# RMS-norm statistics moved to token columns, with the row spread deferred to first use, and the surrounding value-projection steps re-interleaved

A Trainium2 kernel in Tile, reviewed for correctness before it was run.

## The reference

~~~python
import math
import jax
import jax.numpy as jnp
from jax import lax
import numpy as np
D_MODEL = 1024
BATCH = 1
SEQ = 512
DEPTH = 1
CTX_LEN = 256
GRID_W = 64
N_HEADS = 8
HEAD_DIM = 64
V_DIM = 2 * HEAD_DIM
QK_WIDTH = N_HEADS * 2 * HEAD_DIM
ATTN_WIDTH = N_HEADS * V_DIM
POOL_WINDOWS = (2, 4, 8, 16)
POOL_GROUPS = len(POOL_WINDOWS)
POOL_GROUP_DIM = 128
POOL_WIDTH = POOL_GROUPS * POOL_GROUP_DIM
N_BRANCH = 2
D_FF = 2816
ROPE_BASE = 10000.0
ROPE_AXIS_DIM = HEAD_DIM // 2
Q_BLOCK = 128
N_MOD = 9
EPS = 1e-6
Q_OFF = 0
K_OFF = Q_OFF + QK_WIDTH
V_OFF = K_OFF + QK_WIDTH
P_OFF = V_OFF + ATTN_WIDTH
G_OFF = P_OFF + POOL_WIDTH
IN_COLS = G_OFF + N_BRANCH * D_MODEL
kernel_name = "hybrid_diffattn_pool_macaron_dit"
def rms_norm(x, g):
    xf = x.astype(jnp.float32)
    y = xf * lax.rsqrt(jnp.mean(xf * xf, axis=-1, keepdims=True) + EPS)
    return (y * g.astype(jnp.float32)).astype(x.dtype)
def modulate(h, shift, scale):
    return h * (1 + scale) + shift
def swiglu(h, w_gu, w_down):
    a, b = jnp.split(h @ w_gu, 2, axis=-1)
    return (jax.nn.silu(a) * b) @ w_down
def rope_1d(x, pos):
    half = ROPE_AXIS_DIM // 2
    freqs = ROPE_BASE ** (-jnp.arange(half, dtype=jnp.float32) / half)
    ang = pos.astype(jnp.float32)[:, None] * freqs[None, :]
    cos = jnp.cos(ang)[None, :, None, None, :].astype(x.dtype)
    sin = jnp.sin(ang)[None, :, None, None, :].astype(x.dtype)
    x1, x2 = x[..., :half], x[..., half:]
    return jnp.concatenate([x1 * cos - x2 * sin, x2 * cos + x1 * sin], axis=-1)
def rope_2d(x, row_ids, col_ids):
    return jnp.concatenate([rope_1d(x[..., :ROPE_AXIS_DIM], row_ids),
                            rope_1d(x[..., ROPE_AXIS_DIM:], col_ids)], axis=-1)
def split_qk(z):
    return z.reshape(z.shape[0], z.shape[1], N_HEADS, 2, HEAD_DIM)
def split_v(z):
    return z.reshape(z.shape[0], z.shape[1], N_HEADS, V_DIM)
def diff_attn_block(q, k, v, lam):
    s = jnp.einsum("bqhcd,bkhcd->bhcqk", q, k).astype(jnp.float32) * (HEAD_DIM ** -0.5)
    p = jax.nn.softmax(s, axis=-1)
    p = p[:, :, 0] - lam * p[:, :, 1]
    return jnp.einsum("bhqk,bkhe->bqhe", p.astype(v.dtype), v)
def diff_attn_post(o, g_subln, lam_init):
    b, l = o.shape[0], o.shape[1]
    return (rms_norm(o, g_subln) * (1.0 - lam_init)).reshape(b, l, ATTN_WIDTH)
def pool_mix(u, w_pool, pool_scale):
    b, l, _ = u.shape
    t = jnp.arange(l)
    outs = []
    for g, w in enumerate(POOL_WINDOWS):
        ug = u[..., g * POOL_GROUP_DIM:(g + 1) * POOL_GROUP_DIM].astype(jnp.float32)
        cs = jnp.concatenate([jnp.zeros((b, 1, POOL_GROUP_DIM), jnp.float32),
                              jnp.cumsum(ug, axis=1)], axis=1)
        lo = jnp.clip(t - w // 2, 0, l)
        hi = jnp.clip(t + w - w // 2, 0, l)
        mean = (cs[:, hi] - cs[:, lo]) / (hi - lo).astype(jnp.float32)[None, :, None]
        pooled = (mean - ug).astype(u.dtype)
        outs.append(pooled @ w_pool[g])
    return jnp.concatenate(outs, axis=-1) * pool_scale
def branch_merge(attn, pool, gates, w_branch_attn, w_branch_pool, w_out):
    g_attn, g_pool = jnp.split(gates, N_BRANCH, axis=-1)
    y = jax.nn.sigmoid(g_attn) * (attn @ w_branch_attn) + jax.nn.sigmoid(g_pool) * (pool @ w_branch_pool)
    return y @ w_out
def setup_inputs(seed: int = 0) -> dict:
    key = jax.random.key(seed)
    ks = jax.random.split(key, 21)
    def nrm(k, shape, s):
        return jax.random.normal(k, shape, jnp.float32) * s
    return {
        "x": nrm(ks[0], (BATCH, SEQ, D_MODEL), 1.0),
        "c": nrm(ks[1], (BATCH, D_MODEL), 1.0),
        "ctx": nrm(ks[2], (BATCH, CTX_LEN, D_MODEL), 1.0),
        "c_ctx": nrm(ks[3], (D_MODEL,), 1.0),
        "w_mod": nrm(ks[4], (DEPTH, D_MODEL, N_MOD * D_MODEL), 0.5 * D_MODEL ** -0.5),
        "b_mod": nrm(ks[5], (DEPTH, N_MOD * D_MODEL), 0.01),
        "g_norm": 1.0 + nrm(ks[6], (DEPTH, 3, D_MODEL), 0.02),
        "w_ffn_gu": nrm(ks[7], (DEPTH, 2, D_MODEL, 2 * D_FF), D_MODEL ** -0.5),
        "w_ffn_down": nrm(ks[8], (DEPTH, 2, D_FF, D_MODEL), D_FF ** -0.5),
        "w_in": nrm(ks[9], (DEPTH, D_MODEL, IN_COLS), D_MODEL ** -0.5),
        "lambda_q1": nrm(ks[10], (DEPTH, HEAD_DIM), 0.1),
        "lambda_k1": nrm(ks[11], (DEPTH, HEAD_DIM), 0.1),
        "lambda_q2": nrm(ks[12], (DEPTH, HEAD_DIM), 0.1),
        "lambda_k2": nrm(ks[13], (DEPTH, HEAD_DIM), 0.1),
        "g_subln": 1.0 + nrm(ks[14], (DEPTH, V_DIM), 0.02),
        "w_pool": nrm(ks[15], (DEPTH, POOL_GROUPS, POOL_GROUP_DIM, POOL_GROUP_DIM), POOL_GROUP_DIM ** -0.5),
        "pool_scale": 1.0 + nrm(ks[16], (DEPTH, POOL_WIDTH), 0.02),
        "w_branch_attn": nrm(ks[17], (DEPTH, ATTN_WIDTH, D_MODEL), ATTN_WIDTH ** -0.5),
        "w_branch_pool": nrm(ks[18], (DEPTH, POOL_WIDTH, D_MODEL), POOL_WIDTH ** -0.5),
        "w_out": nrm(ks[19], (DEPTH, D_MODEL, D_MODEL), D_MODEL ** -0.5),
        "g_final": 1.0 + nrm(ks[20], (D_MODEL,), 0.02),
    }
def reference(x, c, ctx, c_ctx, w_mod, b_mod, g_norm, w_ffn_gu, w_ffn_down, w_in,
              lambda_q1, lambda_k1, lambda_q2, lambda_k2, g_subln, w_pool, pool_scale,
              w_branch_attn, w_branch_pool, w_out, g_final):
    b, l, _ = x.shape
    rows = l // GRID_W
    row_ids = jnp.repeat(jnp.arange(rows), GRID_W)
    col_ids = jnp.tile(jnp.arange(GRID_W), rows)
    n_blocks = l // Q_BLOCK
    lat, cx = x, ctx
    for layer in range(DEPTH):
        last = layer == DEPTH - 1
        mod_lat = (jax.nn.silu(c) @ w_mod[layer] + b_mod[layer])[:, None, :]
        mod_ctx = (jax.nn.silu(c_ctx) @ w_mod[layer] + b_mod[layer])[None, None, :]
        ml = jnp.split(mod_lat, N_MOD, axis=-1)
        mc = jnp.split(mod_ctx, N_MOD, axis=-1)
        lat = lat + 0.5 * ml[2] * swiglu(modulate(rms_norm(lat, g_norm[layer, 0]), ml[0], ml[1]),
                                         w_ffn_gu[layer, 0], w_ffn_down[layer, 0])
        cx = cx + 0.5 * mc[2] * swiglu(modulate(rms_norm(cx, g_norm[layer, 0]), mc[0], mc[1]),
                                       w_ffn_gu[layer, 0], w_ffn_down[layer, 0])
        h_lat = modulate(rms_norm(lat, g_norm[layer, 1]), ml[3], ml[4])
        h_ctx = modulate(rms_norm(cx, g_norm[layer, 1]), mc[3], mc[4])
        proj_lat = h_lat @ w_in[layer]
        q_l = split_qk(proj_lat[..., Q_OFF:K_OFF])
        k_l = split_qk(proj_lat[..., K_OFF:V_OFF])
        v_l = split_v(proj_lat[..., V_OFF:P_OFF])
        u_l = proj_lat[..., P_OFF:G_OFF]
        gates_l = proj_lat[..., G_OFF:]
        if last:
            proj_ctx = h_ctx @ w_in[layer][:, K_OFF:P_OFF]
            k_c = split_qk(proj_ctx[..., :QK_WIDTH])
            v_c = split_v(proj_ctx[..., QK_WIDTH:])
        else:
            proj_ctx = h_ctx @ w_in[layer]
            q_c = split_qk(proj_ctx[..., Q_OFF:K_OFF])
            k_c = split_qk(proj_ctx[..., K_OFF:V_OFF])
            v_c = split_v(proj_ctx[..., V_OFF:P_OFF])
            u_c = proj_ctx[..., P_OFF:G_OFF]
            gates_c = proj_ctx[..., G_OFF:]
        q_l = rope_2d(q_l, row_ids, col_ids)
        k_l = rope_2d(k_l, row_ids, col_ids)
        k_all = jnp.concatenate([k_c, k_l], axis=1)
        v_all = jnp.concatenate([v_c, v_l], axis=1)
        lam_init = 0.8 - 0.6 * math.exp(-0.3 * layer)
        lam = (jnp.exp(jnp.sum(lambda_q1[layer].astype(jnp.float32) * lambda_k1[layer].astype(jnp.float32)))
               - jnp.exp(jnp.sum(lambda_q2[layer].astype(jnp.float32) * lambda_k2[layer].astype(jnp.float32)))
               + lam_init)
        q_blocks = jnp.moveaxis(q_l.reshape(b, n_blocks, Q_BLOCK, N_HEADS, 2, HEAD_DIM), 1, 0)
        o_blocks = lax.map(lambda qb: diff_attn_block(qb, k_all, v_all, lam), q_blocks)
        o_lat = jnp.moveaxis(o_blocks, 0, 1).reshape(b, l, N_HEADS, V_DIM)
        attn_lat = diff_attn_post(o_lat, g_subln[layer], lam_init)
        pool_lat = pool_mix(u_l, w_pool[layer], pool_scale[layer])
        lat = lat + ml[5] * branch_merge(attn_lat, pool_lat, gates_l, w_branch_attn[layer],
                                         w_branch_pool[layer], w_out[layer])
        if not last:
            attn_ctx = diff_attn_post(diff_attn_block(q_c, k_c, v_c, lam), g_subln[layer], lam_init)
            pool_ctx = pool_mix(u_c, w_pool[layer], pool_scale[layer])
            cx = cx + mc[5] * branch_merge(attn_ctx, pool_ctx, gates_c, w_branch_attn[layer],
                                           w_branch_pool[layer], w_out[layer])
            cx = cx + 0.5 * mc[8] * swiglu(modulate(rms_norm(cx, g_norm[layer, 2]), mc[6], mc[7]),
                                           w_ffn_gu[layer, 1], w_ffn_down[layer, 1])
        lat = lat + 0.5 * ml[8] * swiglu(modulate(rms_norm(lat, g_norm[layer, 2]), ml[6], ml[7]),
                                         w_ffn_gu[layer, 1], w_ffn_down[layer, 1])
    return rms_norm(lat, g_final)
_drawn_inputs = setup_inputs
def setup_inputs(seed=0):
    import zlib
    import numpy as np
    out = dict(_drawn_inputs(seed))
    spreads = {}
    factors = {'b_mod': 5.408,
     'g_norm': 8.0,
     'lambda_q1': 200.0,
     'lambda_k1': 2.924,
     'lambda_q2': 50.704,
     'lambda_k2': 26.168,
     'g_subln': 200.0,
     'pool_scale': 69.341,
     'g_final': 27.467}
    for name, (base, spread) in spreads.items():
        noise = np.random.default_rng([zlib.crc32(name.encode()), seed]).standard_normal(out[name].shape)
        drawn = base * np.exp(spread * noise) if base else spread * noise
        out[name] = jnp.asarray(drawn.astype(out[name].dtype))
    for name, factor in factors.items():
        out[name] = (out[name] * factor).astype(out[name].dtype)
    return out
~~~

## The kernel before

This version passed the check below.

Parts that the change does not touch are left out, as marked.

~~~python
from collections import deque
from contextlib import ExitStack
import numpy as np
import concourse.bass as bass
import concourse.tile as tile
from concourse import mybir
from concourse._compat import with_exitstack
F32 = mybir.dt.float32
F32R = mybir.dt.float32r
AF = mybir.ActivationFunctionType
ALU = mybir.AluOpType
AX = mybir.AxisListType
PSUM = bass.MemoryType.PSUM
P = 128
D = 1024
KT = D // P
SEQ = 512
CTX = 256
KEYS = SEQ + CTX
FF = 2816
NJ = FF // P
HEADS = 8
WINDOWS = (2, 4, 8, 16)
GRID_W = 64
EPS = 1e-6
OUT_SCALE = 0.8
CHUNKS = (4, 4, 4, 4, 2, 4)
ACT_CHUNKS = (2, 5, 8, 3, 4)
MOD_STEPS = (0, 1, 2, 1)
PLAIN1 = 4
PLAIN = 4
PARTS = 4
FILL_0, FILL_A, FILL_B, TAIL = 7.9, 2.8, 2.2, 2.0
Q_COL, K_COL, V_COL, U_COL, G_COL = 0, 1024, 2048, 3072, 3584
V_W = U_COL - V_COL
def shape_constants():
# ... lines 37 to 47 left out
    for g, w in enumerate(WINDOWS):
# ... lines 49 to 51 left out
        edge[g] = np.concatenate([r[:8], r[-8:]])
    edge = np.ascontiguousarray(np.broadcast_to(edge, (P,) + edge.shape))
    return {"rope": np.ascontiguousarray(cs.transpose(1, 0, 2)), "edge": edge,
            "ident": np.eye(P, dtype=np.float32)}
class Filler:
    def __init__(self):
        self.queue = deque()
        self.debt = 0.0
    def add(self, gen):
        self.queue.append(gen)
    def run(self, us):
        us += self.debt
        while us > 0 and self.queue:
            try:
                us -= next(self.queue[0])
            except StopIteration:
                self.queue.popleft()
        self.debt = us if self.queue else 0.0
    def finish(self, gen):
        while gen in self.queue:
            for _ in self.queue[0]:
                pass
            self.queue.popleft()
        self.debt = 0.0
@with_exitstack
def tile_layer(ctx: ExitStack, tc: tile.TileContext, a: dict, out: bass.AP):
    nc = tc.nc
    pool = lambda name, stack=ctx, **kw: stack.enter_context(
        tc.tile_pool(name=name, reuse_waits="tile", **kw))
    cst = pool("cst", bufs=1)
    wts = pool("wts", bufs=4)
    ring = {}
    latest = {}
    dr = ctx.enter_context(tc.tile_pool(name="dr", bufs=1, space=bass.MemoryType.DRAM))
    LAT, CX = 0, 1
    def f32(ap):
        return ap.bitcast(F32)
    def scratch(n=512):
        t = ring["tmp"].tile([P, 528], F32, name="tmp")
        return t[:, 0:n]
    def split(hi, lo, src, lo_engine=None):
        nc.scalar.activation(out=hi, in_=src, func=AF.Copy)
        (lo_engine or nc.vector).tensor_tensor(out=lo, in0=src, in1=f32(hi), op=ALU.subtract)
    def weights(src, lo_engine=None):
        _, k, n = src.shape
        raw = wts.tile([P, 1024], F32, name="w_raw", bufs=3)
        hi = wts.tile([P, 1024], F32R, name="w_hi")
        lo = wts.tile([P, 1024], F32R, name="w_lo")
        v = lambda t: t[:, 0:k * n].rearrange("p (k n) -> p k n", n=n)
        nc.sync.dma_start(out=v(raw), in_=src)
        split(hi[:, 0:k * n], lo[:, 0:k * n], raw[:, 0:k * n], lo_engine)
        return v(hi), v(lo)
    def mm3(outs, wh, wl, acts, start, stop):
        for o, (ah, al) in zip(outs, acts):
            nc.tensor.matmul(out=o, lhsT=wh, rhs=ah, start=start, stop=False)
            nc.tensor.matmul(out=o, lhsT=wh, rhs=al, start=False, stop=False)
        for o, (ah, al) in zip(outs, acts):
            latest["pe"] = nc.tensor.matmul(out=o, lhsT=wl, rhs=ah, start=False, stop=stop)
        return sum(o.shape[-1] for o in outs) * 3 / 2400.0
    ident = cst.tile([P, P], F32, name="ident")
    c_col, bm_col, gn_col, gf_col, pscale_col, sub_col, NV = 0, 16, 88, 112, 120, 124, 125
    vecs = cst.tile([P, NV], F32, name="vecs")
    nc.sync.dma_start(out=vecs, in_=a["vecs"])
    vec = lambda c: vecs[:, c:c + 1]
    ones = cst.tile([P, P], F32, name="ones")
    nc.vector.memset(ones, 1.0)
    mean_w = cst.tile([P, P], F32, name="mean_w")
    nc.vector.memset(mean_w, 1.0 / D)
    eps = cst.tile([P, 1], F32, name="eps")
    nc.vector.memset(eps, EPS)
    eps_o = cst.tile([P, 1], F32, name="eps_o")
    nc.vector.memset(eps_o, EPS * 2.0 ** -16)
    cond = cst.tile([P, KT, 32], F32, name="cond")
    nc.vector.memset(cond, 0.0)
    dummy = cst.tile([P, 1], F32, name="dummy")
# ... lines 127 to 129 left out
    def bank(n=512):
        t = psum["ring"].tile([P, 512], F32, name="ps")
        return t[:, 0:n]
    def table(func, after):
        nc.scalar.activation(out=dummy, in_=after[:, 0:1], func=func, scale=0.0, bias=eps)
    table(AF.Silu, eps)
    for s in range(2):
        nc.scalar.activation(out=cond[:, :, s], in_=vecs[:, c_col + 8 * s:c_col + 8 * s + 8], func=AF.Silu)
    gsub = cst.tile([P, 1], F32, name="gsub")
    nc.vector.tensor_scalar(out=gsub, in0=vec(sub_col), scalar1=OUT_SCALE * 2.0 ** -8, scalar2=None, op0=ALU.mult)
    edge = cst.tile([P, 4, 16], F32, name="edge")
    nlam = cst.tile([P, 1], F32, name="nlam")
    def lambdas():
        lrow = scratch(256).rearrange("p (a b) -> p a b", b=64)
        nc.sync.dma_start(out=lrow, in_=a["lams"].broadcast_to([P, 4, 64]))
        lp = scratch(128).rearrange("p (a b) -> p a b", b=64)
        nc.vector.tensor_tensor(out=lp, in0=lrow[:, 0::2, :], in1=lrow[:, 1::2, :], op=ALU.mult)
        ls = cst.tile([P, 2], F32, name="ls")
        nc.vector.tensor_reduce(out=ls, in_=lp, axis=AX.X, op=ALU.add)
        nc.scalar.activation(out=ls, in_=ls, func=AF.Exp)
        nc.vector.tensor_tensor(out=nlam, in0=ls[:, 1:2], in1=ls[:, 0:1], op=ALU.subtract)
        nc.vector.tensor_scalar(out=nlam, in0=nlam, scalar1=-0.2, scalar2=None, op0=ALU.add)
    mods = cst.tile([P, 72, 2], F32, name="mods")
    half = cst.tile([P, 48], F32, name="half")
    nc.vector.memset(half, 0.0)
    nc.vector.memset(half[:, 16:32], 1.0)
    class StartMods:
        def __init__(self, part):
            self.part, self.tiles = part, {}
        def load(self, kt):
            wm = sw.tile([P, 2, 4, W0], F32, name="wm")
# ... lines 161 to 163 left out
        def step(self, kt):
            if kt == 0:
                self.acc = ps_m.tile([P, 512], F32, name="acc")
            for j in range(4):
                nc.tensor.matmul(out=self.acc[32 * j:32 * j + 32, 0:W0], lhsT=cond[:, kt, :],
                                 rhs=self.tiles[kt][:, j, :], start=(kt == 0), stop=(kt == KT - 1))
        def finish(self):
            row = scratch(W0)
            nc.vector.tensor_copy(out=row, in_=self.acc[:, 0:W0])
            tp = bank(P)
            nc.tensor.transpose(out=tp, in_=row, identity=ident)
            b0 = 2 * self.part
            nc.vector.tensor_tensor(
# ... lines 177 to 180 left out
    class Mod:
        def __init__(self, i, pool_, streams):
            self.i, self.pool, self.streams = i, pool_, streams
        def step(self, kt):
            wm = self.pool.tile([P, D], F32, name="wm")
            nc.gpsimd.dma_start(out=wm, in_=a["wm"][self.i - 2, kt // 2, :, kt % 2])
            if kt == 0:
                self.acc = [self.pool.tile([P, D], F32, name="macc", bufs=2) for _ in self.streams]
# ... lines 189 to 194 left out
        def total(self):
            n, w = len(self.streams), D // 4
            ps = ps_m.tile([P, 512], F32, name="acc")[:, 0:w]
            for j in range(4):
                for s in range(n):
                    nc.tensor.matmul(out=ps[32 * j:32 * j + 32, :], lhsT=half[:, 16 - 16 * s:48 - 16 * s],
                                     rhs=self.acc[s][:, j * w:(j + 1) * w], start=(s == 0), stop=(s == n - 1))
            self.row = scratch(w)
            nc.scalar.activation(out=self.row, in_=ps, func=AF.Copy)
        def finish(self):
            n = len(self.streams)
            tp = bank(8 * n)
            for c in range(2):
                nc.tensor.matmul(out=tp[:, 4 * n * c:4 * n * (c + 1)], lhsT=self.row[:, c * P:(c + 1) * P],
                                 rhs=ident[:, 0::32 // n], start=True, stop=True)
            b = 8 * self.i
            nc.vector.tensor_tensor(
                out=mods[:, b:b + 8, 0:n].rearrange("p (l c) s -> p l c s", c=2),
                in0=tp.rearrange("p (c l s) -> p l c s", c=2, s=n),
                in1=vecs[:, bm_col + b:bm_col + b + 8].rearrange("p (l c) -> p l c", c=2).unsqueeze(3)
                .broadcast_to([P, 4, 2, n]), op=ALU.add)
    def mod(i, kt, s):
        return mods[:, 8 * i + kt, s:s + 1]
    def scale_vec(i, norm, kts=range(KT), ns=2):
        n = len(kts)
        t = mods[:, 8 * i + kts[0]:8 * i + kts[0] + n, 0:ns]
        g = vecs[:, gn_col + 8 * norm + kts[0]:gn_col + 8 * norm + kts[0] + n]
        nc.vector.scalar_tensor_tensor(out=t, in0=t, scalar=1.0, in1=g.unsqueeze(2).broadcast_to([P, n, ns]),
                                       op0=ALU.add, op1=ALU.mult)
    def gate_vec(i, ns=2):
        t = mods[:, 8 * i:8 * i + 8, 0:ns]
        nc.vector.tensor_scalar(out=t, in0=t, scalar1=0.5, scalar2=None, op0=ALU.mult)
    def square_acc(acc, x, first):
        if first:
            nc.scalar.activation(out=acc, in_=x, func=AF.Square)
        else:
            sq = scratch(x.shape[-1])
            nc.scalar.activation(out=sq, in_=x, func=AF.Square)
            nc.vector.tensor_tensor(out=acc, in0=acc, in1=sq, op=ALU.add)
    def spread(cols):
        n = cols.shape[-1]
        o = bank(n * P)
        for t in range(n):
            nc.tensor.transpose(out=o[:, t * P:(t + 1) * P], in_=cols[:, t:t + 1].broadcast_to([P, P]), identity=ident)
        return o
    def norm_rows(acc):
        n = acc.shape[-1]
        m = bank(n)
        nc.tensor.matmul(out=m, lhsT=mean_w, rhs=acc, start=True, stop=True)
        r = scratch(n)
        nc.scalar.activation(out=r, in_=m, func=AF.Sqrt, bias=eps)
        nc.vector.reciprocal(out=r, in_=r)
        return r
    def norm_apply(x, r, scale, shift, hi, lo, use_pool):
        t = scratch(x.shape[-1])
        nc.vector.scalar_tensor_tensor(out=t, in0=x, scalar=scale, in1=r, op0=ALU.mult, op1=ALU.mult)
        if use_pool:
            nc.scalar.activation(out=t, in_=t, func=AF.Identity, bias=shift)
            split(hi, lo, t, nc.gpsimd)
            return t
        else:
            nc.scalar.activation(out=hi, in_=t, func=AF.Identity, bias=shift)
            nc.vector.scalar_tensor_tensor(out=lo, in0=t, scalar=shift, in1=f32(hi), op0=ALU.add, op1=ALU.subtract)
    class Norm:
        def __init__(self, acc, xs, x0, s, scale_i, shift_i, h):
            self.acc, self.xs, self.x0, self.s, self.scale_i, self.shift_i, self.h = acc, xs, x0, s, scale_i, shift_i, h
        def stats(self):
            self.r = norm_rows(self.acc)
        def apply(self, kts, use_pool=True):
            x0, n, s = self.x0, self.acc.shape[-1], self.s
            for kt in kts:
                t = norm_apply(self.xs[kt][:, x0:x0 + n], self.r, mod(self.scale_i, kt, s), mod(self.shift_i, kt, s),
                               self.h[kt][:, 0, x0:x0 + n], self.h[kt][:, 1, x0:x0 + n], use_pool)
            return t
        def inserts(self, first):
            r = {first: self.stats}
            later = KT - 1 - first
            for q in range(later):
                kts = range(KT * q // later, KT * (q + 1) // later)
                r[first + 1 + q] = lambda kts=kts: self.apply(kts)
            return r
    ALL = SEQ + CTX
    first_stack = ExitStack()
    hb_pool = pool("hb", first_stack, bufs=1)
    hb = [hb_pool.tile([P, 2, ALL], F32R, name=f"hb{k}") for k in range(KT)]
    hl_view = [t[:, :, 0:SEQ] for t in hb]
    hc_view = [t[:, :, SEQ:ALL] for t in hb]
    def h_act(h, kt, t0, t1):
        return h[kt][:, 0, t0:t1], h[kt][:, 1, t0:t1]
    class Hidden:
        def __init__(self, w_gu, j, apool, streams, store=None):
            self.w_gu, self.j, self.apool, self.streams, self.store = w_gu, j, apool, streams, store
            self.w = [None, None]
            self.ps = [None, None]
        def prepare(self, part):
            self.w[part] = weights(self.w_gu[part * NJ + self.j, 0])
        def products(self, part, kts, which=None):
            if self.w[part] is None:
                self.prepare(part)
            if self.ps[part] is None:
                self.ps[part] = [bank(n) for _, _, n in self.streams]
            wh, wl = self.w[part]
            idx = range(len(self.streams)) if which is None else which
            us = 0
            for kt in kts:
# ... lines 300 to 303 left out
        def close(self):
            total = sum(n for _, _, n in self.streams)
            if self.store:
                whole = self.apool.tile([P, total], F32, name="gate")
            else:
                self.hi = self.apool.tile([P, total], F32R, name="act_hi")
                self.lo = self.apool.tile([P, total], F32R, name="act_lo")
            off = 0
            for i, (_, _, n) in enumerate(self.streams):
                g = whole[:, off:off + n] if self.store else scratch(n)
                nc.scalar.activation(out=g, in_=self.ps[0][i], func=AF.Silu)
                latest["dve"] = nc.vector.tensor_tensor(out=g, in0=g, in1=self.ps[1][i], op=ALU.mult)
                if not self.store:
# ... lines 317 to 327 left out
    HK = KT // 2
    class Quad:
# ... lines 330 to 332 left out
        def prepare(self):
            if self.w is not None:
                return
            raw = []
            for part in range(2):
                raw.append(wts.tile([P, 1024], F32, name="w_raw", bufs=3))
# ... lines 339 to 341 left out
            def parts(pl, src, name, bufs=None):
                hi = pl.tile([P, 1024], F32R, name=f"{name}_hi", bufs=bufs)
                lo = pl.tile([P, 1024], F32R, name=f"{name}_lo", bufs=bufs)
                n = src.shape[-1]
                split(hi[:, 0:n], lo[:, 0:n], src)
                return [(hi[:, o:o + 512].rearrange("p (k n) -> p k n", n=P), lo[:, o:o + 512].rearrange("p (k n) -> p k n", n=P))
                        for o in range(0, n, 512)]
            s13 = self.wpool.tile([P, 1024], F32, name="s", bufs=2)
            nc.vector.tensor_tensor(out=s13[:, a], in0=u[:, a], in1=u[:, b], op=ALU.add)
            nc.vector.tensor_tensor(out=s13[:, b], in0=g[:, a], in1=u[:, a], op=ALU.add)
            s24 = self.wpool.tile([P, 1024], F32, name="s", bufs=2)
# ... lines 353 to 365 left out
        def all(self, between=None):
# ... lines 367 to 373 left out
            p1, u2, u4 = (self.cpool.tile([P, n], F32, name=i) for i in ("p1", "u2", "u4"))
            def add(out, x, ps, op=ALU.add):
                latest["dve"] = nc.vector.tensor_tensor(out=out, in0=x, in1=ps, op=op)
            nc.scalar.activation(out=p1, in_=self.product("p1"), func=AF.Copy)
            add(gate[:, t0], p1, self.product("p2"))
            p3 = self.product("p3")
# ... lines 380 to 382 left out
            add(gate[:, t1], p3, u4, ALU.subtract)
            nc.scalar.activation(out=gate, in_=gate, func=AF.Silu)
            between()
            p7 = self.product("p7")
# ... lines 387 to 392 left out
    class HalfSums:
        def __init__(self, h, n, pool_, rows, joiner):
            self.h, self.n, self.rows, self.joiner = h, n, rows, joiner
            self.t = [pool_.tile([P, 2, 4, n], F32R, name=f"t{k}") for k in range(HK)]
# ... lines 397 to 417 left out
    class Stored:
        def __init__(self, src, raw_pool, lat_tile, ctx_tile):
            raw = raw_pool.tile([P, ALL], F32, name="act_raw")
# ... lines 421 to 428 left out
    def ffn_down(w_down, j0, acts, spans, after=no_after, held=None, lo_engine=None):
        n = len(acts)
        held = {} if held is None else held
        for i in range(KT):
            i0 = i - i % 2 if n <= 4 else i
            ws = slice((i - i0) * P, (i - i0 + 1) * P)
            if i0 not in held:
                cols = slice(0, 2 * P) if n <= 4 else slice(i % 2 * P, (i % 2 + 1) * P)
                held[i0] = weights(w_down[i0 // 2, 0, :, j0:j0 + n, cols], lo_engine)
            wh, wl = held[i0]
            outs = [bank(s[1]) for s in spans]
# ... lines 440 to 467 left out
    class Stats:
        def __init__(self):
            self.acc = {}
        def __call__(self, i, s, x0, xa):
            if i == 0:
                self.acc[s, x0] = scratch(xa.shape[-1])
            square_acc(self.acc[s, x0], xa, i == 0)
    start_stack = ExitStack()
    ring["tmp"] = pool("tmp_s", start_stack, bufs=8)
    sx = pool("sx", start_stack, bufs=1)
    xl_all = sx.tile([P, KT, SEQ], F32, name="xs")
    xc_all = sx.tile([P, KT, CTX], F32, name="xcs")
# ... lines 480 to 492 left out
    ssq = cst.tile([P, 6], F32, name="ssq")
    ss = bank(6)
    for s, xs, n in ((CX, xc, CTX), (LAT, xl, SEQ)):
        acc = sp.tile([P, n], F32, name=f"sq{s}", bufs=1)
        for kt in range(KT):
            if kt == 0:
                nc.scalar.activation(out=acc, in_=xs[kt], func=AF.Square)
            else:
                sq = sp.tile([P, SEQ], F32, name="sq")[:, 0:n]
                nc.scalar.activation(out=sq, in_=xs[kt], func=AF.Square)
                (nc.vector if s == LAT else nc.gpsimd).tensor_tensor(out=acc, in0=acc, in1=sq, op=ALU.add)
        for t in range(n // P):
            i = 2 * (1 - s) + t
            nc.tensor.matmul(out=ss[:, i:i + 1], lhsT=acc[:, t * P:(t + 1) * P], rhs=mean_w[:, 0:1], start=True, stop=True)
    nc.scalar.activation(out=ssq, in_=ss, func=AF.Sqrt, bias=eps)
    nc.vector.reciprocal(out=ssq, in_=ssq)
    rs = {}
    for s, i0, n in ((CX, 0, 2), (LAT, 2, 4)):
        rs[s] = scratch(n * P)
        nc.scalar.activation(out=rs[s], in_=spread(ssq[:, i0:i0 + n]), func=AF.Copy)
    w_gu1, w_dn1 = a["gu"][0], a["dn"][0]
    HALF = ALL // 2
    both = [(hb, 0, HALF), (hb, HALF, HALF)]
    KP = KT // PARTS
    act_dram = [dr.tile([P, ALL], F32, name=f"act{j}") for j in range(NJ)]
# ... lines 518 to 555 left out
    row = lambda name: gq1.tile([P, ALL], F32, name=name)
# ... lines 557 to 578 left out
    def next_pending(n=1):
        due, closing[:] = list(closing), []
        with tc.issue_after(latest["pe"].ins):
            for m, place in due:
                if place:
                    m.finish()
                else:
                    m.total()
                    closing.append((m, True))
        if any(not place and len(m.streams) == 2 for m, place in due):
            n = 0
# ... lines 590 to 598 left out
    for j, qd in quads1.items():
        qd.all(next_pending if j > PLAIN1 else None)
        if not pending and not closing and not stored:
# ... lines 602 to 604 left out
            for n in range(ACT_CHUNKS[0]):
                t = act_a.tile([P, 2, ALL], F32R, name="act_a")
# ... lines 607 to 614 left out
    def stream_tile():
        t = xo.tile([P, KT, SEQ], F32, name="xo")
# ... lines 617 to 620 left out
    xc_all = xcp.tile([P, KT, CTX], F32, name="xc")
# ... lines 622 to 630 left out
    HCW = CTX + 8
    hcp = None
    hl_new = lambda: [hp.tile([P, 2, SEQ], F32R, name=f"hl{k}") for k in range(KT)]
    hc_new = lambda: [hcp.tile([P, 2, HCW], F32R, name=f"hc{k}")[:, :, 0:CTX] for k in range(KT)]
    def bring(j0, n, own):
        got = []
        for k in range(n):
            if own:
                t = actp.tile([P, 2, ALL], F32R, name="act")
                lt, ct = t[:, :, 0:SEQ], t[:, :, SEQ:ALL]
            else:
                lt = hp.tile([P, 2, SEQ], F32R, name=f"hl{k}")
                ct = hcp.tile([P, 2, HCW], F32R, name=f"hc{k}")[:, :, 0:CTX]
# ... lines 644 to 661 left out
    run(ffn_down(w_dn1, j0, acts, [(SEQ, CTX, xc, 0, 2, CX)], st, held, nc.gpsimd),
        {1: lambda: table(AF.Sqrt, st.acc[CX, 0]), 2: lambda: next_pending(0), 3: lambda: next_pending(0)})
    assert not closing
    scale_vec(7, 2, ns=1)
# ... lines 666 to 668 left out
    run(ffn_down(w_dn1, j0, acts, [(256, 256, xl, 256, 2, LAT)], st, held),
        Norm(st.acc[LAT, 0], xl, 0, LAT, 4, 3, hl).inserts(2))
    norm_last = [Norm(st.acc[LAT, 256], xl, 256, LAT, 4, 3, hl)]
    x_dram = dr.tile([KT, P, SEQ], F32, name="x_dram")
    ffn_stack.close()
# ... lines 674 to 680 left out
    rope = rp.tile([P, 2, SEQ], F32, name="rope")
# ... lines 682 to 697 left out
    def rotate(src, eng):
        sh = scratch()
        nc.vector.stream_shuffle(sh, src, swap)
        eng.tensor_tensor(out=sh, in0=sh, in1=rope[:, 1, :], op=ALU.mult)
        t = scratch()
        nc.vector.tensor_tensor(out=t, in0=src, in1=rope[:, 0, :], op=ALU.mult)
        eng.tensor_tensor(out=t, in0=t, in1=sh, op=ALU.add)
        return t
    qk, v = {}, {}
    q_low = [rp.tile([P, 2, SEQ], F32R, name=f"ql{i}") for i in range(2)]
# ... lines 708 to 712 left out
    def keys(hd):
        k = qp.tile([P, 2, KEYS], F32R, name="k")
# ... lines 715 to 722 left out
    def queries(hd):
        q = qp.tile([P, 2, SEQ], F32R, name="q")
# ... lines 725 to 727 left out
        def done(i, o):
            t = rotate(o, off)
            nc.vector.tensor_scalar(out=t, in0=t, scalar1=0.125, scalar2=None, op0=ALU.mult)
            for c, own, other in ((0, top, bot), (1, bot, top)):
                split(q[own, c, :], ql[own, c, :], t[own], off)
                nc.scalar.activation(out=q[other, c, :], in_=t[own], func=AF.Copy)
        yield from projection(Q_COL + hd * P, [(hl, 0, SEQ)], done, low_parts(hd))
    def values(quarter):
        parts = [weights(a["wv"][quarter, i], low_parts(quarter)) for i in range(2)]
        v[quarter] = []
        for t in range(6):
            h, t0 = (hc, t * P) if t < 2 else (hl, (t - 2) * P)
            o = bank(256)
            for kt in range(KT):
                hh, hlo = h_act(h, kt, t0, t0 + P)
                vh, vl = (w[:, kt % 4, :] for w in parts[kt // 4])
                nc.tensor.matmul(out=o, lhsT=hh, rhs=vh, start=(kt == 0), stop=False)
                nc.tensor.matmul(out=o, lhsT=hh, rhs=vl, start=False, stop=False)
                nc.tensor.matmul(out=o, lhsT=hlo, rhs=vh, start=False, stop=(kt == KT - 1))
                if kt == KT - 1:
                    vh = vp.tile([P, 256], F32R, name="v_hi")
                    vl = vp.tile([P, 256], F32R, name="v_lo")
                    split(vh, vl, o)
                    v[quarter].append((vh, vl))
                if kt % 2:
                    yield 0.65
    v0, k0 = values(0), keys(0)
    for g in (v0, k0):
        for _ in range(8):
            next(g)
    norm_last[0].stats()
    for kt in range(KT):
        next(v0)
        norm_last[0].apply([kt])
    nc.sync.dma_start(out=x_dram.rearrange("k p t -> p k t"), in_=xl_all)
    table(AF.Exp, norm_last[0].r)
    _, o_raw = stream_tile()
    def part_of(gen, n):
        for _ in range(n):
            yield next(gen)
    fill = Filler()
    for g in (v0, k0, queries(0)):
        for _ in g:
            pass
    need = {}
    for hd in range(1, HEADS):
        for g in (keys(hd), queries(hd)):
            fill.add(g)
            need[hd] = g
        if hd % 2:
            vg = values((hd + 1) // 2) if hd + 1 < HEADS else None
        if vg:
            fill.add(part_of(vg, 12))
    psum_stack.close()
    psum_att = ExitStack()
    psum["ring"] = pool("ps_b", psum_att, bufs=4, space=PSUM)
    ps_s = pool("ps_s", psum_att, bufs=2, space=PSUM)
    def hc_pair(i):
        return tuple(hcp.tile([P, SEQ], F32R, name=f"hc{j}") for j in (i, i + 4))
    pin = {}
    PAD = 8
    def pool_windows(g, u):
        w = WINDOWS[g]
        cur, ln, step = u, SEQ + 2 * PAD, 1
        while step < w:
            nxt = scratch(SEQ + 2 * PAD)
            nc.gpsimd.tensor_tensor(out=nxt[:, 0:ln - step], in0=cur[:, 0:ln - step], in1=cur[:, step:ln], op=ALU.add)
            cur, ln, step = nxt, ln - step, 2 * step
# ... lines 796 to 803 left out
    def u_proj(g):
        def done(i, o):
            u = scratch(SEQ + 2 * PAD)
            nc.vector.memset(u[:, 0:PAD], 0.0)
            nc.vector.memset(u[:, PAD + SEQ:], 0.0)
            nc.scalar.activation(out=u[:, PAD:PAD + SEQ], in_=o, func=AF.Copy)
            u = pool_windows(g, u)
            pin[g] = hc_pair(g)
            split(*pin[g], u, nc.gpsimd)
        yield from projection(U_COL + g * P, [(hl, 0, SEQ)], done, nc.gpsimd)
    def scores(hd, qi):
        q, ql, k = qk[hd]["q"], qk[hd]["ql"], qk[hd]["k"]
        qs = slice(qi * P, (qi + 1) * P)
        st = sm.tile([P, 8], F32, name="st")
        e = []
        for c in range(2):
            s = ps_s.tile([P, 2, 512], F32, name="sc")
            for n in range(2):
                ks = slice(n * 384, (n + 1) * 384)
                nc.tensor.matmul(out=s[:, n, 0:384], lhsT=q[:, c, qs], rhs=k[:, c, ks], start=True, stop=False)
                nc.tensor.matmul(out=s[:, n, 0:384], lhsT=ql[:, c, qs], rhs=k[:, c, ks], start=False, stop=True)
            s = s[:, :, 0:384]
            mx = st[:, c:c + 1]
            nc.vector.tensor_reduce(out=mx, in_=s, axis=AX.XY, op=ALU.max, negate=True)
            ec = ep.tile([P, 2, 384], F32, name=f"e{c}", bufs=2 - c)
            nc.scalar.activation(out=ec, in_=s, func=AF.Exp, bias=mx, accum_out=st[:, 2 + c:3 + c])
            e.append(ec)
        nc.vector.reciprocal(out=st[:, 4:6], in_=st[:, 2:4])
        nc.vector.tensor_tensor(out=st[:, 6:7], in0=st[:, 5:6], in1=nlam, op=ALU.mult)
        nc.scalar.activation(out=e[1], in_=e[1], func=AF.Copy, scale=st[:, 6:7])
        nc.vector.scalar_tensor_tensor(out=e[0], in0=e[0], scalar=st[:, 4:5], in1=e[1], op0=ALU.mult, op1=ALU.add)
        return e[0].rearrange("p a b -> p (a b)")
    pt = {}
    def flip(hd, qi, prob):
        if qi % 2 == 0:
            for n, kk in (("a", 4), ("b", 2)):
                pt[n] = (pp.tile([P, kk, 256], F32R, name=f"p{n}_hi"), pp.tile([P, kk, 256], F32R, name=f"p{n}_lo"))
        c0 = (qi % 2) * P
        for n, k0, kk in (("a", 0, 4), ("b", 4, 2)):
            tp = bank(kk * P)
            for j in range(kk):
                nc.tensor.transpose(out=tp[:, j * P:(j + 1) * P], in_=prob[:, (k0 + j) * P:(k0 + j + 1) * P],
                                    identity=ident)
            hi, lo = (t[:, :, c0:c0 + P] for t in pt[n])
# ... lines 848 to 857 left out
    osum = cst.tile([P, HEADS, 4], F32, name="osum")
    def head_squares(hd):
        sq = scratch()
        nc.scalar.activation(out=sq, in_=o_raw[hd], func=AF.Square, scale=2.0 ** -8)
        ss = bank(P)
        for t in range(4):
            nc.tensor.matmul(out=ss[32 * t:32 * t + 32, :], lhsT=ones[:, 0:32], rhs=sq[:, t * P:(t + 1) * P],
                             start=True, stop=True)
        rows = scratch(P)
        nc.vector.tensor_copy(out=rows, in_=ss)
        return rows
    def head_columns(hd, rows):
        tp = bank(P)
        nc.tensor.transpose(out=tp, in_=rows, identity=ident)
        nc.vector.tensor_copy(out=osum[:, hd, :], in_=tp[:, 0::32])
    def zero_after(name, ap):
        t = cst.tile([P, 1], F32, name=name)
        nc.vector.tensor_tensor(out=t, in0=ap, in1=ap, op=ALU.is_lt)
        return t
    def head_scale(h0, h1, eps_o):
        ss = osum[:, h0:h1, :]
        r = cst.tile([P, HEADS, 4], F32, name="orms")[:, 0:h1 - h0, :]
        nc.scalar.activation(out=r, in_=ss, func=AF.Sqrt, scale=1.0 / P, bias=eps_o)
        nc.vector.reciprocal(out=r, in_=r)
        nc.vector.scalar_tensor_tensor(out=ss, in0=ss, scalar=2.0 ** 112, in1=r, op0=ALU.is_lt, op1=ALU.mult)
    def head_norm(hd):
        o = o_raw[hd]
        nc.vector.scalar_tensor_tensor(out=o, in0=o, scalar=gsub, in1=spread(osum[:, hd, :]), op0=ALU.mult, op1=ALU.mult)
    sig = {0: [scratch(), scratch()]}
    gate_ps = {}
    def gate_steps(i, b, lo_engine=None):
        def done(_, o):
            if i:
                gate_ps[i, b] = o
            else:
                nc.scalar.activation(out=sig[i][b], in_=o, func=AF.Copy)
        yield from projection(G_COL + b * D + i * P, [(hl, 0, SEQ)], done, lo_engine)
    prev = None
# ... lines 896 to 932 left out
    def pair(n):
        return yp.tile([P, SEQ], F32R, name=f"{n}_hi"), yp.tile([P, SEQ], F32R, name=f"{n}_lo")
# ... lines 935 to 944 left out
    def gate_out(i):
        if i:
            sig[i] = [sgp.tile([P, SEQ], F32, name=f"sg{b}") for b in range(2)]
        for b in range(2):
            nc.scalar.activation(out=sig[i][b], in_=gate_ps.pop((i, b)) if i else sig[i][b], func=AF.Sigmoid, bias=zero)
    def gates(i):
        for b in range(2):
            gate(i, b)
        gate_out(i)
    oh = [(op.tile([P, SEQ], F32R, name=f"o_hi{k}"), op.tile([P, SEQ], F32R, name=f"o_lo{k}")) for k in range(HEADS)]
# ... lines 955 to 972 left out
    for g in range(4):
        o = bank()
        mm3([o], wph[:, g, :], wpl[:, g, :], [pin[g]], True, True)
        t = scratch()
        nc.vector.tensor_scalar(out=t, in0=o, scalar1=vec(pscale_col + g), scalar2=None, op0=ALU.mult)
        po.append(pair(f"po{g}"))
# ... lines 979 to 994 left out
    hl = [hp.tile([P, 2, SEQ], F32R, name=f"hl{k}") for k in range(KT)]
    st = Stats()
    def merge_out(t0):
        for i in range(KT):
# ... lines 999 to 1002 left out
            xa = xl[i][:, t0:t0 + 256]
            nc.vector.scalar_tensor_tensor(out=xa, in0=o, scalar=mod(5, i, LAT), in1=xa, op0=ALU.mult, op1=ALU.add)
            st(i, LAT, t0, xa)
            yield i
    run(merge_out(0), {4: lambda: table(AF.Sqrt, st.acc[LAT, 0])})
    run(merge_out(256), Norm(st.acc[LAT, 0], xl, 0, LAT, 7, 6, hl).inserts(0))
    br.close()
    hctx_stack.close()
    w_gu2, w_dn2 = a["gu"][1], a["dn"][1]
    ap2 = pool("ap2", bufs=6)
    quad_stack = ExitStack()
    tq = pool("tq", quad_stack, bufs=1)
    wq = pool("wq", quad_stack, bufs=3)
    cq = pool("cq", quad_stack, bufs=2)
    sums = HalfSums(hl, SEQ // 2, tq, lambda name: scratch(SEQ), nc.gpsimd)
    def split_act(q, gate):
        q.hi = ap2.tile([P, SEQ], F32R, name="act_hi")
        q.lo = ap2.tile([P, SEQ], F32R, name="act_lo")
        split(q.hi, q.lo, gate)
    quads = {j: Quad(w_gu2, j, wq, 3, cq, sums, lambda name: scratch(SEQ), split_act) for j in range(PLAIN, NJ)}
    for j, qd in quads.items():
        qd.following = quads.get(j + 1)
    first = [Hidden(w_gu2, j, ap2, [(hl, 0, 256), (hl, 256, 256)]) for j in range(2)]
    norm_last = Norm(st.acc[LAT, 256], xl, 256, LAT, 7, 6, hl)
    first[0].products(0, range(KT), [0])
    norm_last.stats()
    first[0].products(1, range(KT), [0])
    norm_last.apply(range(KT))
    first[1].products(0, range(KT), [0])
    table(AF.Silu, norm_last.r)
    for h_, part in ((first[0], 0), (first[0], 1)):
        h_.products(part, range(KT), [1])
    first[0].close()
    first[1].products(0, range(KT), [1])
    first[1].products(1, range(KT))
    first[1].close()
    for n in range(2):
        h_ = Hidden(w_gu2, 2 + n, ap2, [(hl, 0, SEQ)])
        first.append(h_)
        def halfway(h_=h_, n=n):
            sums.build(2 * n)
            sums.build(2 * n + 1)
        h_.all(halfway)
    fp = None
    class Final:
        def __init__(self, t0, st):
            self.t0, self.st, self.xg, self.tp = t0, st, {}, {}
        def __call__(self, i, s, x0, xa):
            self.st(i, s, x0, xa)
            xg = fp.tile([P, 256], F32, name=f"xg{i}")
            nc.vector.tensor_scalar(out=xg, in0=xa, scalar1=vec(gf_col + i), scalar2=None, op0=ALU.mult)
            self.xg[i] = xg
        def flip(self, i):
            for tt in range(2):
                if i % 4 == 0:
                    self.tp[tt, i // 4] = bank()
                nc.tensor.transpose(out=self.tp[tt, i // 4][:, (i % 4) * P:(i % 4 + 1) * P],
                                    in_=self.xg[i][:, tt * P:(tt + 1) * P], identity=ident)
        def scale(self):
            acc = self.st.acc[LAT, self.t0]
            m = bank(2)
            for tt in range(2):
                nc.tensor.matmul(out=m[:, tt:tt + 1], lhsT=acc[:, tt * P:(tt + 1) * P], rhs=mean_w[:, 0:1],
                                 start=True, stop=True)
            r = fp.tile([P, 2], F32, name="fr")
            nc.scalar.activation(out=r, in_=m, func=AF.Sqrt, bias=eps)
            nc.vector.reciprocal(out=r, in_=r)
            for hf in range(2):
                for tt in range(2):
                    res = fp.tile([P, 512], F32, name=f"res{hf}{tt}")
                    if tt:
                        nc.scalar.activation(out=res, in_=self.tp[tt, hf], func=AF.Copy, scale=r[:, tt:tt + 1])
                    else:
                        nc.vector.tensor_scalar(out=res, in0=self.tp[tt, hf], scalar1=r[:, tt:tt + 1], scalar2=None,
# ... lines 1077 to 1079 left out
    def last2(j0, acts):
# ... lines 1081 to 1085 left out
        run(ffn_down(w_dn2, j0, acts, [(0, 256, xl, 0, 8, LAT)], f[0], held),
            {i: (lambda i=i: (f[0].flip(i - 1), i == 1 and table(AF.Sqrt, st.acc[LAT, 0]))) for i in range(1, KT)})
        steps = {i: (lambda i=i: f[1].flip(i - 1)) for i in range(3, KT)}
        steps[0] = lambda: (f[0].flip(KT - 1), f[0].scale())
# ... lines 1090 to 1094 left out
def lay_out(v):
    def units(w, k, n):
        r, c = w.shape
        return w.reshape(r // (k * P), k, P, c // n, n).transpose(3, 0, 2, 1, 4)
    def rows(t):
# ... lines 1100 to 1121 left out
def kernel(**inputs):
# ... lines 1123 to 1126 left out
    aps = {n: nc.dram_tensor(f"in_{n}", v.shape, mybir.dt.from_np(v.dtype), kind="ExternalInput").ap()
           for n, v in arrays.items()}
    out = nc.dram_tensor("out", (1, SEQ, D), F32, kind="ExternalOutput").ap()
    with tile.TileContext(nc, schedule_with_timeline_sim=True) as tc:
        tile_layer(tc, aps, out[0])
    r = run_bass_kernel_spmd(nc, [{f"in_{n}": v for n, v in arrays.items()}], core_ids=[0])
    return r.results[0]["out"]
~~~

## The change

The `Norm` path used to compute its mean, square root and reciprocal on a `[P, 256]` tile in which every partition held the same row. The new `norm_columns` reduces to one column per 128 tokens, so Sqrt and reciprocal touch only `[P, 2]`. `norm_rows` then spreads the two columns over all partitions with PE transposes and one copy, and it runs lazily in the first `apply`. Value-projection steps are placed between the statistics and the first apply so that TensorE has work while the short chain completes.

~~~diff
--- before.py
+++ after.py
@@ -79,8 +79,9 @@
     pool = lambda name, stack=ctx, **kw: stack.enter_context(
         tc.tile_pool(name=name, reuse_waits="tile", **kw))
     cst = pool("cst", bufs=1)
     wts = pool("wts", bufs=4)
+    nrm = pool("nrm", bufs=2)
     ring = {}
     latest = {}
     dr = ctx.enter_context(tc.tile_pool(name="dr", bufs=1, space=bass.MemoryType.DRAM))
     LAT, CX = 0, 1
@@ -236,15 +237,20 @@
         o = bank(n * P)
         for t in range(n):
             nc.tensor.transpose(out=o[:, t * P:(t + 1) * P], in_=cols[:, t:t + 1].broadcast_to([P, P]), identity=ident)
         return o
-    def norm_rows(acc):
-        n = acc.shape[-1]
+    def norm_columns(acc):
+        n = acc.shape[-1] // P
         m = bank(n)
-        nc.tensor.matmul(out=m, lhsT=mean_w, rhs=acc, start=True, stop=True)
-        r = scratch(n)
+        for t in range(n):
+            nc.tensor.matmul(out=m[:, t:t + 1], lhsT=acc[:, t * P:(t + 1) * P], rhs=mean_w[:, 0:1], start=True, stop=True)
+        r = nrm.tile([P, 2], F32, name="nr")[:, 0:n]
         nc.scalar.activation(out=r, in_=m, func=AF.Sqrt, bias=eps)
         nc.vector.reciprocal(out=r, in_=r)
+        return r
+    def norm_rows(cols):
+        r = scratch(cols.shape[-1] * P)
+        nc.scalar.activation(out=r, in_=spread(cols), func=AF.Copy)
         return r
     def norm_apply(x, r, scale, shift, hi, lo, use_pool):
         t = scratch(x.shape[-1])
         nc.vector.scalar_tensor_tensor(out=t, in0=x, scalar=scale, in1=r, op0=ALU.mult, op1=ALU.mult)
@@ -257,11 +263,14 @@
             nc.vector.scalar_tensor_tensor(out=lo, in0=t, scalar=shift, in1=f32(hi), op0=ALU.add, op1=ALU.subtract)
     class Norm:
         def __init__(self, acc, xs, x0, s, scale_i, shift_i, h):
             self.acc, self.xs, self.x0, self.s, self.scale_i, self.shift_i, self.h = acc, xs, x0, s, scale_i, shift_i, h
+            self.r = None
         def stats(self):
-            self.r = norm_rows(self.acc)
+            self.cols = norm_columns(self.acc)
         def apply(self, kts, use_pool=True):
+            if self.r is None:
+                self.r = norm_rows(self.cols)
             x0, n, s = self.x0, self.acc.shape[-1], self.s
             for kt in kts:
                 t = norm_apply(self.xs[kt][:, x0:x0 + n], self.r, mod(self.scale_i, kt, s), mod(self.shift_i, kt, s),
                                self.h[kt][:, 0, x0:x0 + n], self.h[kt][:, 1, x0:x0 + n], use_pool)
@@ -754,14 +763,18 @@
     v0, k0 = values(0), keys(0)
     for g in (v0, k0):
         for _ in range(8):
             next(g)
+    for _ in range(2):
+        next(v0)
     norm_last[0].stats()
+    next(v0)
     for kt in range(KT):
-        next(v0)
+        if kt < 5:
+            next(v0)
         norm_last[0].apply([kt])
     nc.sync.dma_start(out=x_dram.rearrange("k p t -> p k t"), in_=xl_all)
-    table(AF.Exp, norm_last[0].r)
+    table(AF.Exp, norm_last[0].cols)
     _, o_raw = stream_tile()
     def part_of(gen, n):
         for _ in range(n):
             yield next(gen)
@@ -1028,9 +1041,9 @@
     norm_last.stats()
     first[0].products(1, range(KT), [0])
     norm_last.apply(range(KT))
     first[1].products(0, range(KT), [0])
-    table(AF.Silu, norm_last.r)
+    table(AF.Silu, norm_last.cols)
     for h_, part in ((first[0], 0), (first[0], 1)):
         h_.products(part, range(KT), [1])
     first[0].close()
     first[1].products(0, range(KT), [1])
~~~

## The check

The check is the build for the chip, then a run in the instruction-level simulator with its race detector on. The run must end, and the outputs must be finite and agree with the reference within bounds. The ways it can end:

A. it passes
B. a data race: two accesses to the same memory (SBUF, PSUM or DRAM) that nothing orders, a PSUM bank conflict among them
C. a semaphore race: a wait that different increments can meet, or an increment or clear that is not ordered with a wait and can change what the wait sees
D. deadlock or hang: instructions wait on each other for ever, whether the build finds the cycle, the simulator stops, or the run times out
E. NaN or inf turns up in an output or on the way
F. wrong values: finite, but they differ from the reference by more than the check allows
G. a read of memory that was never written or still holds another tile's data, or an access out of bounds
H. the build refuses the kernel: no space, an operand or instruction that the hardware rules do not allow, or a check of the builder such as low-precision accumulation
I. the chip stops the program with an error

## The review, before the run

**Column layout and arithmetic.** `lhsT=acc[:, t * P:(t + 1) * P], rhs=mean_w[:, 0:1]` gives `m[p, t]`, the mean square of token `t*P+p`. `spread` transposes `cols[:, t:t+1].broadcast_to([P, P])`, so output column `t*P+j` holds `cols[j, t]` on every partition. That is the old row layout of `r`. The start of the kernel already uses the same pair for `ssq` and `rs`, and `Final.scale` uses the same column matmul. The operands stay F32 and `mean_w` is 2^-10, so accuracy does not move.

**Width.** `nrm.tile([P, 2], ...)` allows `n` up to 2. The accumulators are `st.acc[CX, 0]` (CTX = 256) and the LAT halves at 0 and 256, each 256 wide in `ffn_down` and in `merge_out`. So `n = 2` in every visible use.

**PSUM bank `m`.** Two single-matmul groups with `start=True` write columns 0 and 1 of one bank. The second start clears written-bits over the bank but leaves the data, as the Trainium skill's PSUM page states. Neither group accumulates further, so both columns survive. ACT reads only `m[:, 0:2]`, both written. The spread bank has all 256 columns written before the Copy reads them.

**PSUM slots.** Each norm now takes one more ring bank. `m` is freed by Sqrt and the spread bank by Copy, and neither waits on later code. In the value phase the live banks are about one for `k0`, one for `v0`, then `m` or the spread. In the second FFN, `f0p0s0` and `f0p1s0` are live when the spread is written. Five hidden banks are live later, before `first[0].close()`, and the spread can be free by then. The peak there is essentially what it was, so no cycle appears.

**`nrm` slots.** There are five norms over two slots. A tile's last readers are its spread and, for two of them, a `table(...)` call. All of these are emitted before the tile two places later is written. The third tile is read by `table(AF.Exp, norm_last[0].cols)`, well before the fifth is made.

**Scratch ring.** `r` is taken in the first `apply` instead of in `stats`, so it lives for a shorter time. In `merge_out(256)` the order changes from acc, r, sq, t to acc, sq, r, t, with the same count. `r`'s first write needs `cols`, which depends only on earlier work, so holding back later tiles of the tag cannot close a loop. `ring["tmp"]` and `psum["ring"]` do not change between a `stats` and its `apply` in the visible code; `psum_stack.close()` comes after the last apply of the `norm_last[0]` made before it.

**Generator counts.** Previously `v0` advanced 8 + 8 = 16 steps before the drain. Now it is 8 + 2 + 1 + 5 = 16. At four yields per `t` that finishes t = 0..3: the context tokens and latent tokens 0–255. Tokens 256–511 of `hl` are still unread until `norm_last[0]` has applied all eight `kt`. Reads of tokens 128–255 and writes of 256–511 do not overlap.

**Ordering of engines.** matmul, Sqrt, reciprocal, transposes, Copy and the first `scalar_tensor_tensor` all form tile dependencies. PE waits for DVE before the transposes, and DVE needs only the earlier matmul through ACT. No hand-made semaphore is added.

**`table` calls.** They read `cols[:, 0:1]`, which is finite and written on all 128 partitions. With `scale=0.0` the result is as before.

**Leftover users.** Both visible `.r` uses were moved to `.cols`, and `self.r = None` guards the lazy path. A hidden caller of the old `norm_rows(acc)` would break, but none is visible.

**Least trust.** SBUF room deserves the least trust: `nrm` stays open for the whole kernel, and the sizes of several pools are not shown. The cost is only two slots of 8 bytes per partition plus padding. After that come the unseen sizes of the PSUM rings.

Chances: A 90%, B 1%, C 0.5%, D 3%, E 0.5%, F 1.5%, G 1%, H 2%, I 0.5%.

Forecast: A

## The result

The version passed the check. It also gave the right result on a Trainium2 chip.

## Which parts matter

Each of these was run through the same check:

- the change without its part at lines 261 to 264 (from `def stats(self):`) of the kernel before: was refused by the build ("IndexError: slice (Some(0), Some(32768), None) for dimension 1 is out of range [0, 528] for [128, 528] /   line 460, in run: inserts[i]() /   line 268, in stats: self.r = norm_rows(self.acc)")

## Why

**Column statistics give the old row.** `lhsT=acc[:, t * P:(t + 1) * P], rhs=mean_w[:, 0:1]` puts the mean square of token `t*P+p` in `m[p, t]`. `spread` transposes each broadcast column, so column `t*P+j` of the result is `cols[j, t]` on every partition. That is the row `r` that `norm_apply` multiplied by before. The start of the kernel already builds `ssq` and `rs` this way. A slip such as swapping `lhsT` and `rhs` would give a row of `P` values on one partition, which does not match the output `m[:, t:t + 1]` (not run).

**Two starts in one bank.** The loop over `t` issues `start=True, stop=True` twice into the same bank. The Trainium skill's PSUM page says such a start clears the written-bits of the bank but not its data. Each column is finished by one matmul, so nothing accumulates across the clear. Had each column been an accumulation over several matmuls with the two groups interleaved, the second start would have made the first column overwrite its partial sum (not run).

**Changed argument of `norm_rows`.** It now takes `cols`, not `acc`. The run without the change at lines 261 to 264, in `Norm`, shows how tightly these belong together: `self.r = norm_rows(self.acc)` asked `scratch` for 32768 columns, which is 256 times 128, out of 528. It also confirms that the accumulator at that call is 256 wide, so `n` is 2 and `nrm.tile([P, 2], ...)` fits. A caller left in the old form at that width fails in the build. The whole change built, so none remained on the path.

**Lazy spread.** `self.r = None` in `__init__` and the test in `apply` run `norm_rows` once per `Norm`. In `inserts`, `stats` sits at `first` and the applies start at `first + 1`, so `self.cols` exists. The chain matmul, Sqrt, reciprocal, transposes, Copy goes through Tile tiles, so Tile orders it.

**Value steps.** `v0` yields four times per `t`. Before the drain the new code takes 8 + 2 + 1 + 5 = 16 steps, as the old took 8 + 8. Sixteen steps end with `t = 3`, whose latent tokens are 128 to 255. Tokens 256 to 511 are what `norm_last[0]` writes. A seventeenth step emitted ahead of `apply([0])` would read `hl[0]` and `hl[1]` at tokens 256 to 383 before the norm writes them (not run).

**PSUM ring.** In the second FFN, four hidden banks of `first[0]` and one of `first[1]` are held together just before `first[0].close()`. The version before already had these five at that point of the written order. When the spread is first written, only two hidden banks are held. `m` and the spread are released by Sqrt and Copy, which wait on no later code.

**Not settled.** No run changes `nrm`, the step counts or the `table` arguments alone. The sizes of most rings are left out, so the spare room is known only from the pass.

## On a chip

Little is left open here, because the result states that this version also gave the right result on a Trainium2 chip. Nothing shown says how often it was run there, with which inputs beyond the reference's, or whether the new order is faster.

## The review in hindsight

The forecast was right. The steps that decided it were the algebra of `m[p, t]` against `spread`, the count 8 + 2 + 1 + 5 = 16 set against the tokens that `norm_last[0]` writes, and the observation that both new PSUM tiles are released without waiting on later code.

The review left one suspicion open: "A hidden caller of the old `norm_rows(acc)` would break". The build could be expected to catch such a caller, since 256 × 128 columns exceed the 528 of a `scratch` tile, and the run with the part left out shows exactly that.

One count rests on an inference. The review speaks of "five norms over two slots", while four `Norm` uses are printed; the context norm is presumably in lines left out. The slot argument holds with four or five.

It gave SBUF room the least trust. The successful build closes that, and the cost it worked out, two slots of 8 bytes per partition plus padding, was small.

## What to carry to other kernels

When a helper keeps its name but takes a different shape, find every caller and work out what the old argument would produce; here it ran past the tile and the build refused it. When a reduction is turned into columns written by several starting matmuls in one PSUM bank, check that each column is complete before the next start, since a start clears the bank's written-bits but not its data. When generator steps are redistributed around a producer, count the total and name which slice the last step reads.
